# A change to a kernel

A Trainium2 kernel in Tile. Each change is traced through the code before it is run; then its result is given, and at the end why.

## The inputs

From the reference program:

~~~python
D_MODEL = 1024
BATCH = 1
SEQ = 2048
DEPTH = 1
D_PLE = 256
GRID_W = 64
D_NA = D_MODEL // 2
NA_HEADS = 8
NA_HEAD_DIM = D_NA // NA_HEADS
NA_WIN_H = 8
NA_WIN_W = 16
NA_QBLOCK_W = 16
NA_KBLOCK_W = 32
NA_BIAS_H = 2 * NA_WIN_H - 1
NA_BIAS_W = 2 * NA_WIN_W - 1
D_ML = D_MODEL - D_NA
ML_HEADS = 4
ML_HEAD_DIM = D_ML // ML_HEADS
ML_CONV = 5
ML_CHUNK = 128
N_GATES = 4 * ML_HEADS
D_IN = 3 * D_NA + 4 * D_ML + N_GATES
D_MIX = D_NA + D_ML
N_GROUPS = 4
EXPERTS_PER_GROUP = 8
N_EXPERTS = N_GROUPS * EXPERTS_PER_GROUP
TOP_K = 2
D_EXPERT = 512
MOE_BLOCK = 128
EPS = 1e-6
NEG_INF = -1e30
kernel_name = 'hybrid_na2d_mlstm_hmoe_encoder'
_drawn_inputs = setup_inputs
def setup_inputs(seed: int = 0) -> dict:
    key = jax.random.key(seed)
    ks = jax.random.split(key, 26)
    f32 = jnp.float32
    def nrm(k, shape, scale):
        return jax.random.normal(k, shape, f32) * scale
    def gain(k, shape):
        return 1.0 + nrm(k, shape, 0.02)
    f_bias = jnp.linspace(3.0, 6.0, ML_HEADS, dtype=f32)
    b_gate = jnp.concatenate([
        nrm(ks[2], (DEPTH, ML_HEADS), 0.1),
        f_bias + nrm(ks[3], (DEPTH, ML_HEADS), 0.1),
        nrm(ks[4], (DEPTH, ML_HEADS), 0.1),
        f_bias + nrm(ks[5], (DEPTH, ML_HEADS), 0.1)], axis=-1)
    return {
        'x': nrm(ks[0], (BATCH, SEQ, D_MODEL), 1.0),
        'p': nrm(ks[1], (DEPTH, BATCH, SEQ, D_PLE), 1.0),
        'w_in': nrm(ks[6], (DEPTH, D_MODEL, D_IN), D_MODEL ** -0.5),
        'b_gate': b_gate,
        'conv_w': nrm(ks[7], (DEPTH, ML_CONV, 2 * D_ML), ML_CONV ** -0.5),
        'conv_b': nrm(ks[8], (DEPTH, 2 * D_ML), 0.02),
        'rpb': nrm(ks[9], (DEPTH, NA_HEADS, NA_BIAS_H, NA_BIAS_W), 0.1),
        'g_na': gain(ks[10], (DEPTH, D_NA)),
        'g_ml': gain(ks[11], (DEPTH, D_ML)),
        'w_out': nrm(ks[12], (DEPTH, D_MIX, D_MODEL), D_MIX ** -0.5),
        'g_mix': gain(ks[13], (DEPTH, D_MODEL)),
        'g_moe': gain(ks[14], (DEPTH, D_MODEL)),
        'w_route_group': nrm(ks[15], (DEPTH, D_MODEL, N_GROUPS), D_MODEL ** -0.5),
        'b_route_group': nrm(ks[16], (DEPTH, N_GROUPS), 0.01),
        'w_route_expert': nrm(ks[17], (DEPTH, D_MODEL, N_EXPERTS), D_MODEL ** -0.5),
        'b_route_expert': nrm(ks[18], (DEPTH, N_EXPERTS), 0.01),
        'w_exp_gate': nrm(ks[19], (DEPTH, N_EXPERTS, D_MODEL, D_EXPERT), D_MODEL ** -0.5),
        'w_exp_up': nrm(ks[20], (DEPTH, N_EXPERTS, D_MODEL, D_EXPERT), D_MODEL ** -0.5),
        'w_exp_down': nrm(ks[21], (DEPTH, N_EXPERTS, D_EXPERT, D_MODEL), D_EXPERT ** -0.5),
        'g_ple': gain(ks[22], (DEPTH, D_MODEL)),
        'w_ple': nrm(ks[23], (DEPTH, D_PLE, D_MODEL), D_PLE ** -0.5),
        'w_ple_gate': nrm(ks[24], (DEPTH, D_MODEL, D_MODEL), D_MODEL ** -0.5),
        'g_final': gain(ks[25], (D_MODEL,)),
    }
def setup_inputs(seed=0):
    import zlib
    import numpy as np
    out = dict(_drawn_inputs(seed))
    spreads = {}
    factors = {'conv_b': 5.146,
     'g_na': 8.677,
     'g_ml': 16.028,
     'b_route_group': 29.642,
     'b_route_expert': 15.853,
     'g_ple': 64.0,
     'g_final': 7.855,
     'g_moe': 4.965}
    for name, (base, spread) in spreads.items():
        noise = np.random.default_rng([zlib.crc32(name.encode()), seed]).standard_normal(out[name].shape)
        drawn = base * np.exp(spread * noise) if base else spread * noise
        out[name] = jnp.asarray(drawn.astype(out[name].dtype))
    for name, factor in factors.items():
        out[name] = (out[name] * factor).astype(out[name].dtype)
    return out
~~~

## The kernel

This version passes the check below. Parts that the changes do not touch are left out, as marked.

~~~python
import math
from contextlib import ExitStack
import concourse.bass as bass
import concourse.tile as tile
from concourse import mybir
from concourse._compat import with_exitstack
F32 = mybir.dt.float32
R32 = mybir.dt.float32r
BF16 = mybir.dt.bfloat16
I32 = mybir.dt.int32
AF = mybir.ActivationFunctionType
OP = mybir.AluOpType
AX = mybir.AxisListType
PSUM = bass.MemoryType.PSUM
DRAM = bass.MemoryType.DRAM
S = 2048
D = 1024
EPS = 1e-6
NEG = -1e30
CONV = 5
def bcast_rows(ap, n, parts=128, off=0):
    return bass.AP(tensor=ap.tensor, offset=ap.offset + off, ap=[[0, parts], [1, n]])
# ... lines 23 to 29 left out
):
# ... lines 31 to 34 left out
    dpool = ctx.enter_context(tc.tile_pool(name="scratch", bufs=1, space=DRAM))
    cpool = ctx.enter_context(tc.tile_pool(name="consts", bufs=1))
    q_s = dpool.tile([8, 128, S], F32, name="q_s")
    kh_s = dpool.tile([8, 64, S], F32, name="kh_s")
    kl_s = dpool.tile([8, 64, S], F32, name="kl_s")
    v_s = dpool.tile([S, 512], F32, name="v_s")
    qk_s = dpool.tile([1024, S], F32, name="qk_s")
    vm_s = dpool.tile([S, 512], F32, name="vm_s")
    so_s = dpool.tile([S, 512], F32, name="so_s")
    N2, N3 = 10, 3
    NB = 32 + N2 + N3
    NOV = 26
    NT = NB + NOV
    y_s = dpool.tile([2 * S + NT * 128, D], F32, name="y_s")
    ji = cpool.tile([128, 128], I32, name="ji")
    nc.gpsimd.iota(ji, pattern=[[1, 128]], base=0, channel_multiplier=-1)
    ident = cpool.tile([128, 128], F32, name="ident")
    nc.vector.tensor_scalar(ident, ji, 0.0, None, op0=OP.is_equal)
    bg = cpool.tile([128, 16], F32, name="bg")
    nc.sync.dma_start(bg, bcast_rows(b_gate, 16))
    g_i = cpool.tile([128, 2, 4, 16], F32, name="g_i")
    g_f = cpool.tile([128, 2, 4, 16], F32, name="g_f")
    def tok(c):
        return slice(c * 128, c * 128 + 128)
    def rsqrt(pool, ss, n, w):
        v = pool.tile([128, w], F32, name="rs_v")
        nc.vector.tensor_scalar(v, ss, -0.5 / n, -0.5 * EPS, op0=OP.mult, op1=OP.add)
        ri = pool.tile([128, w], I32, name="rs_i")
        nc.vector.tensor_scalar(ri, v.bitcast(I32), 0x7fffffff, 1, op0=OP.bitwise_and, op1=OP.logical_shift_right)
        nc.vector.tensor_scalar(ri, ri, -1, 0x5f3759df - (1 << 22), op0=OP.mult, op1=OP.add)
        r = pool.tile([128, w], F32, name="rs_r")
        t = pool.tile([128, w], F32, name="rs_t")
# ... lines 67 to 76 left out
    def rms_scale(pool, src, n, sq):
        ss = pool.tile([128, 1], F32, name="ss")
        nc.scalar.activation(sq, src, AF.Square, accum_out=ss)
        return rsqrt(pool, ss, n, 1)
    def split(hi, lo, src, sc=1.0):
        nc.scalar.activation(hi, src, AF.Copy, scale=sc)
        if sc == 1.0:
            nc.vector.tensor_tensor(lo, src, hi.bitcast(F32), op=OP.subtract)
        else:
            nc.vector.scalar_tensor_tensor(lo, src, sc, hi.bitcast(F32), op0=OP.mult, op1=OP.subtract)
    def sb(stack, name, bufs, side=None):
        return stack.enter_context(tc.tile_pool(name=name, bufs=bufs, side=side, reuse_waits="tile"))
    def psb(stack, name, bufs, side=None):
        return stack.enter_context(tc.tile_pool(name=name, bufs=bufs, space=PSUM, side=side, reuse_waits="tile"))
    RW = 1088
    rp_s = dpool.tile([8, 128, RW], F32, name="rp_s")
    yn_s = dpool.tile([S, 512], F32, name="yn_s")
    nm_s = dpool.tile([128, 128], F32, name="nm_s")
    wi_s = dpool.tile([128, 128], F32, name="wi_s")
    kn_s = dpool.tile([S, 512], F32, name="kn_s")
    cb_s = dpool.tile([16, 128, 516], F32, name="cb_s")
    h_s = dpool.tile([S, D], F32, name="h_s")
    t_s = dpool.tile([S, D], F32, name="t_s")
    ple_s = dpool.tile([S, D], F32, name="ple_s")
    KC0 = (0, 8, 24, 32)
    CT = (0, 1, 1, 2)
    RB = ((0, 0, 12, 0), (8, 4, 16, -4), (16, 12, 16, -4), (24, 20, 12, -4))
    u_c = cpool.tile([128, 8, 16], F32, name="u_c")
    ws_c = cpool.tile([128, 8, 16], F32, name="ws_c")
    gd_c = cpool.tile([128, 8, 16], F32, name="gd_c")
    dcb = cpool.tile([128, 8, 16], F32, name="dcb")
    logit = cpool.tile([128, 16, 36], F32, name="logit")
    rev = cpool.tile([128, 128], F32, name="rev")
    ones = cpool.tile([128, 128], F32, name="ones")
    def gate_prep(gp, gps):
        j2 = gp.tile([128, 128], I32, name="j2", tag="g_b")
# ... lines 113 to 115 left out
        def T(nm, tag=None):
            return gp.tile([128, 128], F32, name=nm, tag=tag or nm)
        def P(shape):
            return gps.tile(shape, F32, name="gps", tag="mm")
        def local(src, nm):
            ps = P([128, 128])
            v = src.rearrange("p d h c -> p (d h c)")
            nc.tensor.matmul(ps[0:64], v[:, 0:64], ident, start=True, stop=True)
            nc.tensor.matmul(ps[64:128], v[:, 64:128], rev, start=True, stop=True)
            t = T(nm)
            nc.vector.tensor_copy(t, ps)
            return t
# ... lines 128 to 132 left out
        nc.scalar.activation(e, e, AF.Exp, scale=-1.0)
# ... lines 134 to 150 left out
        cm = gp.tile([128, 1], F32, name="g_cm")
# ... lines 152 to 158 left out
        row = gp.tile([1, 2, 8, 16], F32, name="g_row")
        nc.vector.tensor_copy(row.rearrange("p a b c -> p a (b c)"), pr)
        mrow = gp.tile([1, 8, 17], F32, name="g_mr")
# ... lines 162 to 164 left out
        mp_ = gp.tile([1, 8, 16], F32, name="g_mp")
# ... lines 166 to 170 left out
        mc = gp.tile([128, 1], F32, name="g_mc")
        nc.vector.tensor_copy(mc, pc)
        M = T("g_M", "g_e")
# ... lines 174 to 182 left out
        nc.scalar.activation(gd, gd, AF.Exp, scale=-1.0)
# ... lines 184 to 190 left out
        def turned(src):
            ps = P([128, 128])
            nc.tensor.transpose(ps, src, ident)
            t = gp.tile([128, 128], F32, name="g_t", bufs=2)
            nc.vector.tensor_copy(t, ps)
            return t
# ... lines 197 to 211 left out
    def na_phase(wk, psc):
        v_r = v_s.rearrange("(r c) d -> r c d", c=64)
        qhs, kls = [], []
        for i in range(2):
            qhs.append(wk.tile([128, 512], R32, name=f"qh{i}", bufs=1))
            kls.append(wk.tile([128, 1280], R32, name=f"kl{i}", bufs=1))
            nc.gpsimd.dma_start(qhs[i][64:128, :], na_hot[i])
        gna = wk.tile([128, 512], F32, name="gna", bufs=1)
# ... lines 220 to 223 left out
        def prep(u):
# ... lines 225 to 229 left out
            if h % 4 == 0 and j == 0:
                vL = []
                for rg in range(5):
                    r_ = K0 + 4 * rg
                    vL.append([])
                    for cb in range(4):
                        t = wk.tile([128, 256], F32, name="vL", tag="vL", bufs=22)
# ... lines 237 to 240 left out
            if h % 4 == 0:
                cur["o"] = dict(cur["o"])
                cur["o"][j] = wk.tile([128, 4, 256], F32, name="o_all", bufs=3)
            if j == 0:
                kd = wk.tile([128, 1280], R32, name="kd")
# ... lines 246 to 251 left out
                bt = wk.tile([128, 528], F32, name="bt")
# ... lines 253 to 256 left out
            qt = wk.tile([128, 512], R32, name="qt")
# ... lines 258 to 260 left out
            mn = wk.tile([128, 4], F32, name="mn", bufs=3)
            sm = wk.tile([128, 4], F32, name="sm", bufs=3)
            return cur["k"] + (cur["v"], cur["o"][j], qt, qh, mn, sm)
        def score(u, cb, t):
# ... lines 265 to 271 left out
            sc = psc.tile([128, 512], F32, name="sc")
# ... lines 273 to 276 left out
            pt = wk.tile([128, 512], F32, name="pt", tag="pt", bufs=3)
# ... lines 278 to 283 left out
        def turn_p(u, cb, pt):
            pr, hg, h, j = units[u]
            nch = RB[pr * 2 + j][2] // 4
            tp = psc.tile([128, 4, 128], F32, name="tp")
            for c in range(nch):
                nc.tensor.transpose(tp[:, c, :], pt[:, c * 128:(c + 1) * 128], ident)
            pT = wk.tile([128, 4, 128], F32, name="pT")
            if cb % 2:
                nc.vector.tensor_copy(pT[:, :nch, :], tp[:, :nch, :])
            else:
                nc.scalar.activation(pT[:, :nch, :], tp[:, :nch, :], AF.Copy)
            return pT
        def weigh_v(u, cb, pT, t, po):
# ... lines 297 to 305 left out
            if cb == 3:
                rs = wk.tile([128, 4, 1], F32, name="rs")
# ... lines 308 to 311 left out
        def steps():
            T = {0: prep(0)}
            P, Q, O = {}, {}, {}
            n = len(units) * 4
            for i in range(n + 2):
# ... lines 317 to 325 left out
                if 2 <= i:
                    u, cb = divmod(i - 2, 4)
                    if cb == 0:
                        O[u] = psc.tile([128, 4, 64], F32, name="po", bufs=1)
# ... lines 330 to 332 left out
        def finish(o_all, r0, hg):
            ss = wk.tile([128, 4, 4], F32, name="ss_o")
            for cp in range(2):
                sq = wk.tile([128, 8, 64], F32, name="sq_o", tag="pt", bufs=3)
# ... lines 337 to 350 left out
    FILL = 8 * 512
    def drain(g):
        for _ in g:
            pass
    def pull(g, n=1):
        for _ in range(n):
            if next(g, self_) is self_:
                return False
        return True
    self_ = object()
    wo = ExitStack()
    na = ExitStack()
    with ExitStack() as ph:
        apool = sb(ph, "a_act", 2)
        epool = sb(ph, "a_ev", 2)
        pmm = psb(ph, "a_mm", 3)
        gml = epool.tile([128, 512], F32, name="gml", bufs=1)
        cw = epool.tile([128, CONV, 8], F32, name="cw", bufs=1)
        cb_ = epool.tile([128, 8], F32, name="cb_", bufs=1)
        tail = epool.tile([128, 8, 4], F32, name="tail", bufs=1)
        wpools = []
        def load_w(c0, w, sc=1.0):
            wpool = wpools[-1]
            pieces = []
            for k0 in range(0, 8, 2):
                raw = wpool.tile([128, 2, w], F32, name="w_raw", tag="w_raw", bufs=3)
                nc.sync.dma_start(raw, w_in[k0 * 128:(k0 + 2) * 128, c0:c0 + w].rearrange("(k p) c -> p k c", p=128))
                hi = wpool.tile([128, 2, w], R32, name="w_hi", tag="w_hi")
                lo = wpool.tile([128, 2, w], R32, name="w_lo", tag="w_lo")
                split(hi, lo, raw, sc)
                pieces.append((hi, lo))
            return pieces
        aT = {}
        def norm_block(xpool, ptp, b):
            hi = apool.tile([128, 8, 512], R32, name="a_hi", tag="a_hi")
            lo = apool.tile([128, 8, 512], R32, name="a_lo", tag="a_lo")
            aT[b] = (hi, lo)
            for t in range(4):
                r0 = b * 512 + t * 128
                xt = xpool.tile([128, D], F32, name="xt")
                nc.sync.dma_start(xt, x[r0:r0 + 128, :])
                xn = xpool.tile([128, D], F32, name="xn")
                r = rms_scale(xpool, xt, D, xn)
                nc.vector.scalar_tensor_tensor(xn, xt, r, gm, op0=OP.mult, op1=OP.mult)
                for k0 in (0, 4):
                    tp = ptp.tile([128, 4, 128], F32, name="tp")
# ... lines 397 to 399 left out
        def group(ps, pairs):
            n = len(pairs)
            cols, c = 0, ps.shape[1]
            for i, (l_, r_) in enumerate(pairs):
                nc.tensor.matmul(ps, l_, r_, start=(i == 0), stop=(i == n - 1))
                cols += c
                if cols >= FILL and i < n - 1:
                    cols = 0
                    yield
        def col_group(W, ct, b):
            hi, lo = aT[b]
            ps = pmm.tile([128, 512], F32, name="mm")
            sl = slice(ct * 128, ct * 128 + 128)
            pairs = []
            for k in range(8):
                wh, wl = (w_[:, k % 2, sl] for w_ in W[k // 2])
                pairs += [(wh, hi[:, k, :]), (wh, lo[:, k, :]), (wl, hi[:, k, :])]
            yield from group(ps, pairs)
            return ps
        def row_group(W, w, b, t):
            hi, lo = aT[b]
            ps = pmm.tile([128, 512], F32, name="mm")
            sl = slice(t * 128, t * 128 + 128)
            pairs = []
            for k in range(8):
                wh, wl = (w_[:, k % 2, :w] for w_ in W[k // 2])
                pairs += [(hi[:, k, sl], wh), (hi[:, k, sl], wl), (lo[:, k, sl], wh)]
            yield from group(ps[:, :w], pairs)
            return ps
        def do_qk(W, u, b, pool, is_k):
            for ct in range(2):
                h0 = u * 4 + ct * 2
                ps = yield from col_group(W, ct, b)
                eh = pool.tile([128, 512], R32, name="eh")
                el = pool.tile([128, 512], R32, name="el")
# ... lines 435 to 447 left out
        def do_v(W, u, b):
            for t in range(4):
                ps = yield from row_group(W, 256, b, t)
                ev = epool.tile([128, 512], F32, name="ev")
                nc.scalar.activation(ev[:, :256], ps[:, :256], AF.Copy)
                r0 = b * 512 + t * 128
                nc.scalar.dma_start(v_s[r0:r0 + 128, u * 256:u * 256 + 256], ev[:, :256])
                yield
        def do_vog(W, u, b):
            c0 = u * 260
            for t in range(4):
                ps = yield from row_group(W, 260, b, t)
                ev = epool.tile([128, 512], F32, name="ev")
# ... lines 461 to 479 left out
        def do_mqk(W, u, b):
            for ct in range(2):
                c = u * 2 + ct
                z = epool.tile([128, 520], F32, name="z")
# ... lines 484 to 496 left out
                acc = epool.tile([128, 520], F32, name="acc")
# ... lines 498 to 509 left out
        with ExitStack() as p0:
# ... lines 511 to 513 left out
            gm = xpool.tile([128, D], F32, name="gm", bufs=1)
            nc.sync.dma_start(gm, bcast_rows(g_mix, D))
            def unit(kind, u):
                if kind == "q":
                    return load_w(u * 256, 256, 0.125), lambda W, b: do_qk(W, u, b, xpool, False)
                if kind == "k":
                    return load_w(512 + u * 256, 256), lambda W, b: do_qk(W, u, b, xpool, True)
                if kind == "v":
                    return load_w(1024 + u * 256, 256), lambda W, b: do_v(W, u, b)
                if kind == "g":
                    return load_w(2560 + u * 260, 260), lambda W, b: do_vog(W, u, b)
                return load_w(1536 + u * 256, 256), lambda W, b: do_mqk(W, u, b)
            def run(units, blocks):
                us = [unit(*u) for u in units]
                for b in blocks:
                    for W, f in us:
                        drain(f(W, b))
            def late(units, blocks):
                us = [unit(*units[0])]
                for i in range(len(units)):
                    if i + 1 < len(units):
                        us.append(unit(*units[i + 1]))
                    W, f = us[i]
                    for b in blocks:
                        yield from f(W, b)
# ... lines 539 to 547 left out
            rt = xpool.tile([8, 26, 32], F32, name="xt")
# ... lines 549 to 567 left out
        nas = na_phase(sb(na, "n_w", 2, "right"), psb(na, "n_sc", 2, "right"))
        with tc.manual_schedule(engines={mybir.EngineType.PE}):
            fill = late([("g", 3), ("g", 0), ("g", 1), ("g", 2)] + [("m", u) for u in (2, 3, 0, 1)], (2, 3))
            gate = gate_prep(gw, pmm)
            n = 0
            while pull(fill):
                pull(nas)
                if n >= 20:
                    pull(gate)
                n += 1
            drain(gate)
    if stop <= 2:
        return
    with ExitStack() as ph:
        lc = sb(ph, "l_c", 1)
        lw = sb(ph, "l_w", 2)
        pqk = psb(ph, "l_qk", 1)
        pst = psb(ph, "l_st", 2)
        mk = []
        for d, op in ((0, OP.is_lt), (1, OP.is_gt)):
            m = lc.tile([128, 1, 128], F32, name=f"mk{d}")
            nc.vector.tensor_scalar(m[:, 0, :], ji, 0.0, NEG, op0=op, op1=OP.mult)
            mk.append(m.to_broadcast([128, 4, 128]))
        gmo = lc.tile([128, D], F32, name="gmo")
        nc.sync.dma_start(gmo, bcast_rows(g_moe, D))
        wr = lc.tile([128, 8, 36], F32, name="wr")
# ... lines 594 to 596 left out
        def load_vm(c):
            v1 = lw.tile([128, 4, 129], F32, name="v1")
            nc.sync.dma_start(v1[:, :, 0:128], vm_s[tok(c), :].rearrange("p (h e) -> p h e", h=4))
            nc.vector.memset(v1[:, :, 128:129], 1.0)
            return v1
        def weigh(d, cc, v1):
            vw = lw.tile([128, 4, 129], F32, name="vw")
            wv = ws_c[:, d * 4:d * 4 + 4, cc:cc + 1]
            nc.gpsimd.tensor_tensor(vw, v1, wv.to_broadcast([128, 4, 129]), op=OP.mult)
            return vw
        def new_state(d, cc, C, Cn, kn, vw, hps=(0, 1)):
            for hp in hps:
                st = pst.tile([128, 2, 129], F32, name="st")
                for j in range(2):
                    h = hp * 2 + j
                    nc.tensor.matmul(st[:, j, :], kn[:, h, :], vw[:, h, :], start=True, stop=True)
                for j in range(2):
                    h = hp * 2 + j
                    nc.vector.scalar_tensor_tensor(Cn[:, h, :], C[:, h, :], dcb[:, d * 4 + h, cc:cc + 1], st[:, j, :],
                                                   op0=OP.mult, op1=OP.add)
        def state():
            return lw.tile([128, 4, 129], F32, name="Cn", tag="C", bufs=3)
        def zero_state():
            C = state()
            nc.vector.memset(C, 0.0)
            return C
        def back_load(c):
            kT = lw.tile([128, 4, 128], F32, name="kT")
            nc.sync.dma_start(kT, qv[:, 4:8, tok(c)])
            return kT, load_vm(c)
        def back_turn(c, kT):
            ps = pqk.tile([128, 4, 128], F32, name="qk")
            for h in range(4):
                nc.tensor.transpose(ps[:, h, :], kT[:, h, :], ident)
            kn = lw.tile([128, 4, 128], F32, name="kn")
            nc.scalar.activation(kn, ps, AF.Copy)
            nc.scalar.dma_start(kn_s[tok(c), :], kn.rearrange("p h e -> p (h e)"))
            return kn
        with tc.manual_schedule(engines={mybir.EngineType.PE}):
            C = zero_state()
            ld = {15: back_load(15)}
            kn = back_turn(15, ld[15][0])
            for c in range(15, -1, -1):
                pull(nas)
                nc.gpsimd.dma_start(cb_s[c], C.rearrange("p h e -> p (h e)"))
                if c:
                    ld[c - 1] = back_load(c - 1)
                    vw = weigh(1, 15 - c, ld[c][1])
                    kn2 = back_turn(c - 1, ld[c - 1][0])
                    pull(nas)
                    Cn = state()
                    new_state(1, 15 - c, C, Cn, kn, vw)
                    C, kn = Cn, kn2
            drain(nas)
        na.close()
        wopool = sb(wo, "wo", 2, "right")
        his, los = [], []
        for k in range(8):
            raw = lw.tile([128, D], F32, name="wo_raw", bufs=3)
            nc.sync.dma_start(raw, w_out[0, k * 128:(k + 1) * 128, :])
            hi = wopool.tile([128, D], R32, name="wo_hi", bufs=8)
            lo = wopool.tile([128, D], R32, name="wo_lo", bufs=8)
            split(hi, lo, raw)
            his.append(hi)
            los.append(lo)
        pnd = psb(ph, "l_nd", 2)
        pmm = psb(ph, "l_mm", 3)
        def scores(c):
            qT = lw.tile([128, 4, 128], F32, name="qT")
            nc.sync.dma_start(qT, qv[:, 0:4, tok(c)])
            kT = lw.tile([128, 4, 128], F32, name="kT")
            nc.sync.dma_start(kT, qv[:, 4:8, tok(c)])
            qk = pqk.tile([128, 4, 128], F32, name="qk")
            for h in range(4):
                nc.tensor.matmul(qk[:, h, :], kT[:, h, :], qT[:, h, :], start=True, stop=True)
            out_ = []
            for d in range(2):
                cc = c if d == 0 else 15 - c
                bc = lw.tile([128, 4, 128], F32, name="bc")
                nc.sync.dma_start(bc, bass.AP(tensor=nm_s.tensor, offset=nm_s.offset + (d * 64 + cc) * 128,
                                              ap=[[0, 128], [2048, 4], [1, 128]]))
                qw = lw.tile([128, 4, 128], F32, name="qw", bufs=4)
                nc.sync.dma_start(qw, bass.AP(tensor=wi_s.tensor, offset=wi_s.offset + (d * 64 + cc) * 128,
                                              ap=[[0, 128], [2048, 4], [1, 128]]))
                nc.gpsimd.tensor_tensor(bc, bc, mk[d], op=OP.add)
                nc.gpsimd.tensor_tensor(qw, qw, qT, op=OP.mult)
                E = lw.tile([128, 4, 128], F32, name="E", bufs=4)
                for h in range(4):
                    nc.scalar.activation(E[:, h, :], bc[:, h, :], AF.Exp, bias=u_c[:, d * 4 + h, cc:cc + 1])
                nc.vector.tensor_tensor(E, qk, E, op=OP.mult)
                out_.append((E, qw))
            v1 = load_vm(c)
            Cb = lw.tile([128, 4, 129], F32, name="Cb")
            nc.sync.dma_start(Cb, cb_s[c].rearrange("p (h e) -> p h e", h=4))
            kn = lw.tile([128, 4, 128], F32, name="kn")
            nc.sync.dma_start(kn, kn_s[tok(c), :].rearrange("p (h e) -> p h e", h=4))
            so = lw.tile([128, 4, 128], F32, name="so")
            nc.sync.dma_start(so, so_s[tok(c), :].rearrange("p (h e) -> p h e", h=4))
            return out_, v1, Cb, kn, so
        def mix(c, d, hf, Eq, v1, Cd):
            cc = c if d == 0 else 15 - c
            E, qw = Eq
            dn = lw.tile([128, 4], F32, name="dn")
            for hp_ in range(2):
                nd = pnd.tile([128, 2, 129], F32, name="nd", tag="nd")
                for j in range(2):
                    h = hp_ * 2 + j
                    nc.tensor.matmul(nd[:, j, :], E[:, h, :], v1[:, h, :], start=True, stop=False)
                    nc.tensor.matmul(nd[:, j, :], qw[:, h, :], Cd[:, h, :], start=False, stop=True)
                dv = dn[:, hp_ * 2:hp_ * 2 + 2]
                gv = gd_c[:, d * 4 + hp_ * 2:d * 4 + hp_ * 2 + 2, cc]
                nc.vector.scalar_tensor_tensor(dv, nd[:, :, 128], -1.0, gv, op0=OP.mult, op1=OP.max)
                nc.vector.tensor_tensor(dv, nd[:, :, 128], dv, op=OP.max)
                nc.vector.reciprocal(dv, dv)
                for j in range(2):
                    h = hp_ * 2 + j
                    src = nd[:, j, 0:128]
                    if d == 0:
                        nc.scalar.activation(hf[:, h, :], src, AF.Copy, scale=dn[:, h:h + 1])
                    else:
                        nc.vector.scalar_tensor_tensor(hf[:, h, :], src, dn[:, h:h + 1], hf[:, h, :],
                                                       op0=OP.mult, op1=OP.add)
        def head_norm(hf, so):
            ss = lw.tile([128, 4], F32, name="ss_m")
            sq = lw.tile([128, 128], F32, name="sq_m", bufs=1)
            for h in range(4):
                nc.scalar.activation(sq, hf[:, h, :], AF.Square, accum_out=ss[:, h:h + 1])
            r = rsqrt(lw, ss, 128, 4)
            for h in range(4):
                nc.vector.scalar_tensor_tensor(hf[:, h, :], hf[:, h, :], r[:, h:h + 1], so[:, h, :],
                                               op0=OP.mult, op1=OP.mult)
        def turn(c, hf):
            yn = lw.tile([128, 512], F32, name="yn")
            nc.sync.dma_start(yn, yn_s[tok(c), :])
            yh = lw.tile([128, 8, 128], R32, name="yh")
            yl = lw.tile([128, 8, 128], R32, name="yl")
            for k0 in (0, 4):
                ty = pmm.tile([128, 4, 128], F32, name="mm")
                for j in range(4):
                    src = yn[:, j * 128:j * 128 + 128] if k0 == 0 else hf[:, j, :]
                    nc.tensor.transpose(ty[:, j, :], src, ident)
                split(yh[:, k0:k0 + 4, :], yl[:, k0:k0 + 4, :], ty)
            return yh, yl
        def project(c2, yh, yl, hx):
            ps = pmm.tile([128, 512], F32, name="mm")
            cs = slice(c2 * 512, c2 * 512 + 512)
            m = 0
            for k in range(8):
                for a_, w_ in ((yh, his[k]), (yh, los[k]), (yl, his[k])):
                    nc.tensor.matmul(ps, a_[:, k, :], w_[:, cs], start=(m == 0), stop=(m == 23))
                    m += 1
            nc.vector.tensor_tensor(hx[:, cs], ps, hx[:, cs], op=OP.add)
        def norm_t(c, hx):
            nc.gpsimd.dma_start(h_s[tok(c), :], hx)
            tn = lw.tile([128, D], F32, name="tn")
            r = rms_scale(lw, hx, D, tn)
            nc.vector.scalar_tensor_tensor(tn, hx, r, gmo, op0=OP.mult, op1=OP.mult)
            nc.gpsimd.dma_start(t_s[tok(c), :], tn)
            return tn
        def turn_t(tn):
            tT = lw.tile([128, 8, 128], F32, name="tT", bufs=1)
            for k0 in (0, 4):
                tp = pmm.tile([128, 4, 128], F32, name="mm")
                for k in range(4):
                    nc.tensor.transpose(tp[:, k, :], tn[:, (k0 + k) * 128:(k0 + k + 1) * 128], ident)
                nc.scalar.activation(tT[:, k0:k0 + 4, :], tp, AF.Copy)
            return tT
        def route(c, tT):
            lg = pmm.tile([128, 36], F32, name="mm")
            for k in range(8):
                nc.tensor.matmul(lg, tT[:, k, :], wr[:, k, :], start=(k == 0), stop=(k == 7))
            nc.vector.tensor_copy(logit[:, c, :], lg)
        C = zero_state()
        s0, s1, s2, s3 = {}, {}, {}, {}
        with tc.manual_schedule(engines={mybir.EngineType.PE}):
            for i in range(20):
                c1, c2, c3, c4 = i - 1, i - 2, i - 3, i - 4
                if 0 <= c1 < 16:
                    Eqs, v1, Cb, kn, so = s0.pop(c1)
                    hf = lw.tile([128, 4, 128], F32, name="hf")
                    if c1 < 15:
                        vw = weigh(0, c1, v1)
                        Cn = state()
                        new_state(0, c1, C, Cn, kn, vw, (0,))
                    mix(c1, 0, hf, Eqs[0], v1, C)
                    if c1 < 15:
                        new_state(0, c1, C, Cn, kn, vw, (1,))
                        C = Cn
                    mix(c1, 1, hf, Eqs[1], v1, Cb)
                    head_norm(hf, so)
                    s1[c1] = hf
                if 0 <= c2 < 16:
                    s2[c2] = turn(c2, s1.pop(c2))
                if 0 <= c3 < 16:
                    yh, yl = s2.pop(c3)
                    hx = lw.tile([128, D], F32, name="hx")
                    nc.sync.dma_start(hx, x[tok(c3), :])
                    project(0, yh, yl, hx)
                if 0 <= c4 < 16:
                    tT = turn_t(s3.pop(c4))
                if i < 16:
                    s0[i] = scores(i)
                if 0 <= c3 < 16:
                    project(1, yh, yl, hx)
                    s3[c3] = norm_t(c3, hx)
                if 0 <= c4 < 16:
                    route(c4, tT)
    wo.close()
    if stop <= 3:
        return
    w1 = cpool.tile([128, 16], F32, name="w1")
    w2 = cpool.tile([128, 16], F32, name="w2")
    idx = cpool.tile([128, NT], I32, name="idx")
    dst = cpool.tile([128, NT], I32, name="dst")
    eid = cpool.tile([1, 32], I32, name="eid")
    oid = cpool.tile([1, NOV], I32, name="oid")
    novr = cpool.tile([1, 1], I32, name="novr")
    with ExitStack() as ph:
        pp = sb(ph, "p_w", 2, "right")
        pps = psb(ph, "p_ps", 2)
        rp = sb(ph, "r_w", 1, "right")
        rps = psb(ph, "r_ps", 1)
        def rt3(nm, n=32):
            return rp.tile([128, 16, n], F32, name=nm)
        def b3(ap, n):
            return ap.rearrange("p (c o) -> p c o", o=1).to_broadcast([128, 16, n])
        def be(ap, n=32):
            return ap.rearrange("p (o e) -> p o e", o=1).to_broadcast([128, 16, n])
        def tt(o, a, b_, op):
            nc.vector.tensor_tensor(o, a, b_, op=op)
        br = rp.tile([128, 36], F32, name="br")
        nc.sync.dma_start(br[:, 0:4], bcast_rows(b_route_group, 4))
        nc.sync.dma_start(br[:, 4:36], bcast_rows(b_route_expert, 32))
        io = rp.tile([128, 128], F32, name="io")
        nc.gpsimd.iota(io, pattern=[[1, 128]], base=0, channel_multiplier=0, allow_small_or_imprecise_dtypes=True)
        vcol = rp.tile([128, 32], F32, name="vcol")
        nc.gpsimd.iota(vcol, pattern=[[128, 32]], base=1, channel_multiplier=1, allow_small_or_imprecise_dtypes=True)
        dump = rp.tile([128, NT], F32, name="dump")
        nc.gpsimd.iota(dump, pattern=[[128, NT]], base=2 * S + 1, channel_multiplier=1,
                       allow_small_or_imprecise_dtypes=True)
        tri = rp.tile([128, 128], BF16, name="tri")
        nc.vector.tensor_scalar(tri, ji, 0.0, None, op0=OP.is_gt)
        oneb = rp.tile([128, 128], BF16, name="oneb")
# ... lines 840 to 844 left out
        def red(nm, src, op):
            o = rp.tile([128, 16], F32, name=nm)
            nc.vector.tensor_reduce(o, src, axis=AX.X, op=op)
            return o
        def first_max(nm, src, n):
            m = red(nm + "m", src, OP.max)
            eq = rt3(nm + "e", n)
            tt(eq, src, b3(m, n), OP.is_lt)
            nc.vector.scalar_tensor_tensor(eq, eq, 1000.0, be(io[:, 0:n], n), op0=OP.mult, op1=OP.add)
            ix = red(nm + "i", eq, OP.min)
            tt(eq, be(io[:, 0:n], n), b3(ix, n), OP.is_equal)
            return m, eq
# ... lines 857 to 868 left out
        oh = rp.tile([128, 16, 32], BF16, name="oh")
# ... lines 870 to 884 left out
        px = rps.tile([128, 16, 32], F32, name="px")
        nc.tensor.matmul(px.rearrange("p c e -> p (c e)"), tri, ohv, start=True, stop=True)
        tb = rps.tile([128, 16, 32], F32, name="tb")
        nc.tensor.matmul(tb.rearrange("p c e -> p (c e)"), oneb, ohv, start=True, stop=True)
        pre = rp.tile([128, 17, 32], F32, name="pre")
# ... lines 890 to 895 left out
        def r1(nm):
            return rp.tile([128, 32], F32, name=nm)
        key = r1("key")
        nc.vector.scalar_tensor_tensor(key, cnt, 32.0, io[:, 0:32], op0=OP.mult, op1=OP.subtract)
        cmpm = rp.tile([128, 32, 32], F32, name="cmpm")
# ... lines 901 to 918 left out
        ovi = rp.tile([128, 32], I32, name="ovi")
# ... lines 920 to 935 left out
        ecol = rp.tile([32, 2], F32, name="ecol")
# ... lines 937 to 939 left out
        def by_rank(col, row, op, hi_, o_):
            pc = rps.tile([32, 32], F32, name="pc")
            nc.tensor.matmul(pc[:, 0:1], row[0:1, :], ones[0:1, 0:1], start=True, stop=True)
            rc = rp.tile([32, 1], F32, name="rc", bufs=2)
            nc.vector.tensor_copy(rc, pc[:, 0:1])
            em = rp.tile([32, 32], F32, name="em", bufs=2)
            nc.vector.tensor_scalar(em, io[0:32, 0:32], rc, None, op0=op)
            pe_ = rps.tile([32, 32], F32, name="pc")
            nc.tensor.matmul(pe_[0:1, :], ecol[:, col:col + 1], em, start=True, stop=True)
            nc.vector.tensor_scalar(o_, pe_[0:1, 0:hi_], 31.0, None, op0=OP.min)
# ... lines 950 to 952 left out
        pix = rps.tile([128, NT], F32, name="pix")
        n = 0
        iom = io[:, 0:NT]
        for kk, o_ in enumerate((oh1, oh2)):
            tt(o_, o_, sl, OP.mult)
            sf = red(f"sf{kk}", o_, OP.add)
            bi = rp.tile([128, 16], I32, name=f"bi{kk}")
            nc.vector.tensor_copy(bi, sf)
            nc.vector.tensor_scalar(bi, bi, 7, None, op0=OP.arith_shift_right)
            bf = rp.tile([128, 16], F32, name=f"bf{kk}")
            nc.vector.tensor_copy(bf, bi)
            of = rp.tile([128, 16], F32, name=f"of{kk}")
            nc.vector.scalar_tensor_tensor(of, bf, -128.0, sf, op0=OP.mult, op1=OP.add)
            for c in range(16):
                oo = rp.tile([128, 128], F32, name="oo", bufs=3)
                nc.gpsimd.tensor_scalar(oo, io, of[:, c:c + 1], None, op0=OP.is_equal)
                ob = rp.tile([128, NT], F32, name="ob", bufs=3)
# ... lines 970 to 973 left out
        ixs = rp.tile([128, NT], F32, name="ixs")
# ... lines 975 to 980 left out
        wpr = pp.tile([128, 2, D], F32, name="wpr", bufs=1)
        nc.sync.dma_start(wpr, w_ple[0].rearrange("(k p) c -> p k c", p=128))
        wph = pp.tile([128, 2, D], R32, name="wph", bufs=1)
        wpl = pp.tile([128, 2, D], R32, name="wpl", bufs=1)
        split(wph, wpl, wpr)
        for c in range(16):
            pt = pp.tile([128, 256], F32, name="pt_p")
            nc.sync.dma_start(pt, p[0, 0, tok(c), :])
            tp = pps.tile([128, 2, 128], F32, name="ptp")
            for k in range(2):
                nc.tensor.transpose(tp[:, k, :], pt[:, k * 128:k * 128 + 128], ident)
            th = pp.tile([128, 2, 128], R32, name="pth")
            tl = pp.tile([128, 2, 128], R32, name="ptl")
            split(th, tl, tp)
            po = pp.tile([128, D], F32, name="po_p")
            for c2 in range(2):
                ps = pps.tile([128, 512], F32, name="pmm")
# ... lines 998 to 1007 left out
    with ExitStack() as ph:
        NPC = 14
        wp = ph.enter_context(tc.tile_pool(name="m_w", reuse_waits="tile", bufs=NPC))
        pgu = ph.enter_context(tc.tile_pool(name="m_gu", reuse_waits="tile", bufs=4, space=PSUM))
        ptr = ph.enter_context(tc.tile_pool(name="m_tr", reuse_waits="tile", bufs=2, space=PSUM))
        py = ph.enter_context(tc.tile_pool(name="m_y", reuse_waits="tile", bufs=2, space=PSUM))
        def piece(src):
            raw = wp.tile([128, D], F32, name="m_raw", tag="m_raw", bufs=4)
            nc.sync.dma_start(raw.rearrange("p (k c) -> p k c", k=src.shape[1]), src)
            hi = wp.tile([128, D], R32, name="m_hi", tag="m_hi")
            lo = wp.tile([128, D], R32, name="m_lo", tag="m_lo")
            split(hi, lo, raw)
            return hi, lo
        def expert(ev):
            out_ = []
            for w_, rows in ((w_exp_gate, 256), (w_exp_up, 256), (w_exp_down, 128)):
                out_.append([piece(w_[0, bass.ds(ev, 1), k * rows:(k + 1) * rows, :]
                                   .rearrange("o (k p) f -> p (o k) f", p=128)) for k in range(4)])
            return out_
        def transposed(pool, src, n, nm, bufs):
            hi = pool.tile([128, n, 128], R32, name=nm + "h", bufs=bufs)
            lo = pool.tile([128, n, 128], R32, name=nm + "l", bufs=bufs)
            for k0 in range(0, n, 4):
                tp = ptr.tile([128, 4, 128], F32, name="tr")
                for k in range(4):
                    nc.tensor.transpose(tp[:, k, :], src[:, (k0 + k) * 128:(k0 + k + 1) * 128], ident)
                split(hi[:, k0:k0 + 4, :], lo[:, k0:k0 + 4, :], tp)
            return hi, lo
        def prod(pairs, pieces, w, c0):
            per = D // w
            n = per * len(pieces)
            for q, (wh, wl) in enumerate(pieces):
                for ps, hi, lo in pairs:
                    for kk in range(per):
                        k = q * per + kk
                        o = kk * w + c0
                        for i, (a_, w_) in enumerate(((hi, wh), (hi, wl), (lo, wh))):
                            nc.tensor.matmul(ps, a_[:, k, :], w_[:, o:o + 512], start=(k == 0 and i == 0),
                                             stop=(k == n - 1 and i == 2))
        with tc.tile_pool(name="m_x", reuse_waits="tile", bufs=2) as mp:
            scat = []
            def blocks(weights, ixs_, dsts, again=False):
                xs = []
                for ix in ixs_:
                    xg = mp.tile([128, D], F32, name="xg", bufs=3)
# ... lines 1053 to 1055 left out
                gps_ = [(pgu.tile([128, 512], F32, name="gu"), xh, xl) for xh, xl in xs]
                prod(gps_, weights[0], 512, 0)
                hss = []
                for ps, _, _ in gps_:
                    hs = mp.tile([128, 512], F32, name="hs", bufs=3)
                    nc.scalar.activation(hs, ps, AF.Silu)
                    hss.append(hs)
                ups_ = [(pgu.tile([128, 512], F32, name="gu"), xh, xl) for xh, xl in xs]
                prod(ups_, weights[1], 512, 0)
                for hs, (ps, _, _), ds_ in zip(hss, ups_, dsts):
                    nc.vector.tensor_tensor(hs, ps, hs, op=OP.mult)
                    hh, hl = transposed(mp, hs, 4, "h", 2)
                    yo = mp.tile([128, D], F32, name="yo")
                    for c2 in range(2):
                        ps_y = py.tile([128, 512], F32, name="py")
# ... lines 1071 to 1079 left out
            with tc.For_i(0, nov) as j:
                oe = mp.tile([1, 1], I32, name="oe")
                nc.vector.tensor_copy(oe, oid[0:1, bass.ds(j, 1)])
                ov_ = nc.sync.value_load(oe[0:1, 0:1], min_val=0, max_val=31)
                ox = mp.tile([128, 1], I32, name="ox")
                nc.vector.tensor_copy(ox, idx[:, bass.ds(j + NB, 1)])
                od = mp.tile([128, 1], I32, name="od")
# ... lines 1087 to 1102 left out
        ep = ph.enter_context(tc.tile_pool(name="e_x", reuse_waits="tile", bufs=2))
        gpl = ep.tile([128, D], F32, name="gpl", bufs=1)
        nc.sync.dma_start(gpl, bcast_rows(g_ple, D))
        gfi = ep.tile([128, D], F32, name="gfi", bufs=1)
        nc.sync.dma_start(gfi, bcast_rows(g_final, D))
        wg = [piece(w_ple_gate[0, k * 128:k * 128 + 128, :].rearrange("(k p) f -> p k f", p=128)) for k in range(8)]
        def ple_in(c):
            h = ep.tile([128, D], F32, name="h2", bufs=3)
            nc.sync.dma_start(h, h_s[tok(c), :])
            pl = ep.tile([128, D], F32, name="pl")
            nc.sync.dma_start(pl, ple_s[tok(c), :])
            for r0, w_ in ((0, w1), (S, w2)):
                yg = ep.tile([128, D], F32, name="yg")
                nc.sync.dma_start(yg, y_s[r0 + c * 128:r0 + c * 128 + 128, :])
                nc.vector.scalar_tensor_tensor(h, yg, w_[:, c:c + 1], h, op0=OP.mult, op1=OP.add)
            n_ = ep.tile([128, D], F32, name="n2")
# ... lines 1119 to 1121 left out
        def ple_out(c, h, pl, nh, nl):
            n_ = ep.tile([128, D], F32, name="n3")
            for c2 in range(2):
                ps = pgu.tile([128, 512], F32, name="gu")
                prod([(ps, nh, nl)], wg, 1024, c2 * 512)
                cs = slice(c2 * 512, c2 * 512 + 512)
                nc.scalar.activation(n_[:, cs], ps, AF.Sigmoid)
            nc.vector.tensor_tensor(n_, n_, pl, op=OP.mult)
            nc.vector.tensor_tensor(h, h, n_, op=OP.add)
            r = rms_scale(ep, h, D, n_)
            nc.vector.scalar_tensor_tensor(n_, h, r, gfi, op0=OP.mult, op1=OP.mult)
            nc.gpsimd.dma_start(out[tok(c), :], n_)
# ... lines 1134 to 1139 left out
_INS = ['x', 'p', 'w_in', 'b_gate', 'conv_w', 'conv_b', 'rpb', 'g_na', 'g_ml', 'w_out', 'g_mix', 'g_moe',
# ... lines 1141 to 1161 left out
def host_arrays(inputs):
    import numpy as np
    arrays = {n: np.ascontiguousarray(inputs[n]) for n in _INS}
    arrays['na_hot'], arrays['na_bad'] = _na_consts()
    return arrays
def kernel(**inputs):
# ... lines 1168 to 1171 left out
    for name, a in host_arrays(inputs).items():
        arrays[f"in_{name}_dram"] = a
        args.append(nc.dram_tensor(f"in_{name}_dram", a.shape, mybir.dt.from_np(a.dtype), kind="ExternalInput").ap())
    args.append(nc.dram_tensor("out_0_dram", (1, S, D), F32, kind="ExternalOutput").ap())
# ... lines 1176 to 1180 left out
~~~

## The check

Each version is built for the chip and then run in the instruction-level simulator with its race detector on. The run must end, and the outputs must be finite and agree with the reference within bounds. A version can fail by a data race, a semaphore race, a deadlock, NaN or inf, wrong values, a read of memory that it has not written, or a refusal by the build. The simulator fills memory that was never written with NaN and refuses most reads of bytes that still belong to an earlier tile. Tile gives a tile its slot at its first write; tiles of one tag take their slots in the order in which the code first writes them, while other ready work may be reordered; a deadlock over slots is found when the kernel is built. The race detector takes semaphore waits and drains, with what follows from them, as order. Queue order serves between TensorE's matmuls and transposes, except in the row-tile case below; on another engine it does not order a compute instruction's write after an earlier compute instruction's read, whatever the distance. It also counts as data races, when nothing orders them, two engines on one PSUM bank and 32-partition quadrant, reads included; two matmuls from different row tiles of one tiling mode into one bank and quadrant; and two Pool instructions in which different Q7 cores both read or both write the same 16 partitions, the cores being counted from each operand's start partition. A wait on an engine's compute instruction covers its earlier compute instructions. Most reads of SBUF or PSUM bytes last written under another tensor's name are refused, padding included.

## Change 1, to the kernel above

~~~diff
--- before.py
+++ after.py
@@ -599,8 +599,12 @@
             nc.sync.dma_start(v1[:, :, 0:128], vm_s[tok(c), :].rearrange("p (h e) -> p h e", h=4))
             nc.vector.memset(v1[:, :, 128:129], 1.0)
             return v1
-        def weigh(d, cc, v1):
+        def weigh(d, cc, v1, act=False):
             vw = lw.tile([128, 4, 129], F32, name="vw")
+            if act:
+                for h in range(4):
+                    nc.scalar.activation(vw[:, h, :], v1[:, h, :], AF.Copy, scale=ws_c[:, d * 4 + h, cc:cc + 1])
+                return vw
             wv = ws_c[:, d * 4:d * 4 + 4, cc:cc + 1]
             nc.gpsimd.tensor_tensor(vw, v1, wv.to_broadcast([128, 4, 129]), op=OP.mult)
             return vw
@@ -632,35 +636,6 @@
             nc.scalar.activation(kn, ps, AF.Copy)
             nc.scalar.dma_start(kn_s[tok(c), :], kn.rearrange("p h e -> p (h e)"))
             return kn
-        with tc.manual_schedule(engines={mybir.EngineType.PE}):
-            C = zero_state()
-            ld = {15: back_load(15)}
-            kn = back_turn(15, ld[15][0])
-            for c in range(15, -1, -1):
-                pull(nas)
-                nc.gpsimd.dma_start(cb_s[c], C.rearrange("p h e -> p (h e)"))
-                if c:
-                    ld[c - 1] = back_load(c - 1)
-                    vw = weigh(1, 15 - c, ld[c][1])
-                    kn2 = back_turn(c - 1, ld[c - 1][0])
-                    pull(nas)
-                    Cn = state()
-                    new_state(1, 15 - c, C, Cn, kn, vw)
-                    C, kn = Cn, kn2
-            drain(nas)
-        na.close()
-        wopool = sb(wo, "wo", 2, "right")
-        his, los = [], []
-        for k in range(8):
-            raw = lw.tile([128, D], F32, name="wo_raw", bufs=3)
-            nc.sync.dma_start(raw, w_out[0, k * 128:(k + 1) * 128, :])
-            hi = wopool.tile([128, D], R32, name="wo_hi", bufs=8)
-            lo = wopool.tile([128, D], R32, name="wo_lo", bufs=8)
-            split(hi, lo, raw)
-            his.append(hi)
-            los.append(lo)
-        pnd = psb(ph, "l_nd", 2)
-        pmm = psb(ph, "l_mm", 3)
         def scores(c):
             qT = lw.tile([128, 4, 128], F32, name="qT")
             nc.sync.dma_start(qT, qv[:, 0:4, tok(c)])
@@ -685,6 +660,8 @@
                     nc.scalar.activation(E[:, h, :], bc[:, h, :], AF.Exp, bias=u_c[:, d * 4 + h, cc:cc + 1])
                 nc.vector.tensor_tensor(E, qk, E, op=OP.mult)
                 out_.append((E, qw))
+            return out_
+        def sides(c):
             v1 = load_vm(c)
             Cb = lw.tile([128, 4, 129], F32, name="Cb")
             nc.sync.dma_start(Cb, cb_s[c].rearrange("p (h e) -> p h e", h=4))
@@ -692,7 +669,40 @@
             nc.sync.dma_start(kn, kn_s[tok(c), :].rearrange("p (h e) -> p h e", h=4))
             so = lw.tile([128, 4, 128], F32, name="so")
             nc.sync.dma_start(so, so_s[tok(c), :].rearrange("p (h e) -> p h e", h=4))
-            return out_, v1, Cb, kn, so
+            return v1, Cb, kn, so
+        with tc.manual_schedule(engines={mybir.EngineType.PE}):
+            s0, s1, s2, s3 = {}, {}, {}, {}
+            C = zero_state()
+            ld = {15: back_load(15)}
+            kn = back_turn(15, ld[15][0])
+            for c in range(15, -1, -1):
+                pull(nas)
+                nc.gpsimd.dma_start(cb_s[c], C.rearrange("p h e -> p (h e)"))
+                if c:
+                    ld[c - 1] = back_load(c - 1)
+                    vw = weigh(1, 15 - c, ld[c][1], True)
+                    kn2 = back_turn(c - 1, ld[c - 1][0])
+                    pull(nas)
+                    Cn = state()
+                    new_state(1, 15 - c, C, Cn, kn, vw)
+                    C, kn = Cn, kn2
+                if c == 2:
+                    E0 = scores(0)
+            s0[0] = E0, sides(0)
+            drain(nas)
+        na.close()
+        wopool = sb(wo, "wo", 2, "right")
+        his, los = [], []
+        for k in range(8):
+            raw = lw.tile([128, D], F32, name="wo_raw", bufs=3)
+            nc.sync.dma_start(raw, w_out[0, k * 128:(k + 1) * 128, :])
+            hi = wopool.tile([128, D], R32, name="wo_hi", bufs=8)
+            lo = wopool.tile([128, D], R32, name="wo_lo", bufs=8)
+            split(hi, lo, raw)
+            his.append(hi)
+            los.append(lo)
+        pnd = psb(ph, "l_nd", 2)
+        pmm = psb(ph, "l_mm", 3)
         def mix(c, d, hf, Eq, v1, Cd):
             cc = c if d == 0 else 15 - c
             E, qw = Eq
@@ -767,12 +777,11 @@
                 nc.tensor.matmul(lg, tT[:, k, :], wr[:, k, :], start=(k == 0), stop=(k == 7))
             nc.vector.tensor_copy(logit[:, c, :], lg)
         C = zero_state()
-        s0, s1, s2, s3 = {}, {}, {}, {}
         with tc.manual_schedule(engines={mybir.EngineType.PE}):
-            for i in range(20):
+            for i in range(1, 20):
                 c1, c2, c3, c4 = i - 1, i - 2, i - 3, i - 4
                 if 0 <= c1 < 16:
-                    Eqs, v1, Cb, kn, so = s0.pop(c1)
+                    Eqs, (v1, Cb, kn, so) = s0.pop(c1)
                     hf = lw.tile([128, 4, 128], F32, name="hf")
                     if c1 < 15:
                         vw = weigh(0, c1, v1)
@@ -795,7 +804,7 @@
                 if 0 <= c4 < 16:
                     tT = turn_t(s3.pop(c4))
                 if i < 16:
-                    s0[i] = scores(i)
+                    s0[i] = scores(i), sides(i)
                 if 0 <= c3 < 16:
                     project(1, yh, yl, hx)
                     s3[c3] = norm_t(c3, hx)
~~~

### Trace

1. The diff, hunk by hunk.
 - `weigh` gains `act=False`. With it set, four ScalarE `activation(... AF.Copy, scale=ws_c[:, d * 4 + h, cc:cc + 1])` fill tile `vw` (`lw`, 2 slots).
 - The backward loop, `na.close()`, the `wopool` loads and the pools `pnd` and `pmm` are removed from before `scores`.
 - `scores(c)` now returns only `out_`. A new `sides(c)` makes `v1`, `Cb`, `kn`, `so`.
 - The backward loop returns after `sides`, with `weigh(..., True)`, `E0 = scores(0)` at `c == 2`, and `s0[0] = E0, sides(0)` before `drain(nas)`. The closing, weight and pool lines follow it.
 - `s0..s3` are created earlier, the forward loop is `range(1, 20)`, the unpack is nested, and `s0[i]` becomes a pair.

2. ScalarE `weigh`: values and operands. For d=1, c=15, cc=0: the old code took `ws_c[:, 4:8, 0:1]` broadcast over 129 columns. The new one takes `ws_c[:, 4 + h, 0:1]` for h=0..3, a [128,1] operand, over `v1[:, h, :]` of 129 columns. At c=8, cc=7; at c=1, cc=14. Column 128 of each head is 1.0 from `nc.vector.memset(v1[:, :, 128:129], 1.0)` and gets the same weight. The Trainium skill's "ScalarE: Activation LUTs" states `func(scale * in + bias)` with scale allowed as a [128,1] pointer operand. All operands lie in SBUF in fp32, and the four calls write all 516 columns. The product is the same.

3. Does moving the writer of `vw` lose an order? Both DMA and VectorE write `v1`, and ScalarE reads it; PE reads `vw` in `nc.tensor.matmul(st[:, j, :], kn[:, h, :], vw[:, h, :], ...)`. All are tile accesses, so Tile makes the waits RAW, and slot reuse waits for the PE readers. First `vw` uses: c=15 slot 0, c=14 slot 1, c=13 slot 0 after the matmuls of c=15. The first forward `vw` is written by Pool at i=1 as the 16th tile of the tag, after a release. No wait was carried by Pool order alone.

4. Names at the early call. `scores` now stands above the backward loop and uses `pqk`, `lw`, `mk`, `qv`, `u_c`, none from `pnd` or `pmm`. `mk` is built above it; `qv` is defined in left-out lines but `back_load`, also called in this phase, reads it. Are `nm_s`, `wi_s` and `u_c` written before c=2? They come from `gate_prep`, whose body is partly left out. `drain(gate)` finishes its issue before this phase begins. The raw `bass.AP(tensor=nm_s.tensor, ...)` names the same tensor as before, so the dependency goes with it. `qk_s` chunk 0 comes from the projections, ended by `while pull(fill)`.

5. PSUM while `na` is open. `pqk` has one "qk" slot, `pst` two "st" slots, the `n_sc` pool shows `sc` 2, `tp` 2, `po` 1: 1+2+5=8 banks, the full PSUM. `scores` adds no tag: its `qk` is [128,4,128] fp32, 2048 bytes, in the same slot. The order on the tag at c=2 is: transposes of chunk 1 from `back_turn(1, ...)`, read by `nc.scalar.activation(kn, ps, AF.Copy)`; then matmuls of `scores(0)`, read twice by `nc.vector.tensor_tensor(E, qk, E, op=OP.mult)`; then at c=1 the transposes of chunk 0.

6. Can that single slot close a cycle, with PE fixed to program order? The c=1 transposes wait for both E products. Those need Exp on ScalarE, which needs `bc` (DMA plus Pool add), and the `scores(0)` matmuls, already earlier on PE. None of `qT`, `bc`, `qw`, `E` has an earlier tile in `lw`; `E` has 4 slots and 2 are taken, `qw` likewise, `bc` exactly 2 for 2. Nothing in that chain waits on a later PE instruction. ScalarE and VectorE work of `nas` issued earlier depends on PE work issued earlier too. The slot drains.

7. `kT`, 2 slots. kT(15) slot 0, kT(14) slot 1, kT(13) slot 0, and so on; kT(2) slot 1, kT(1) slot 0. At c=2 the code writes kT(1), `back_turn(1)` reads it, then `scores(0)` takes slot 1, whose kT(2) was last read by `back_turn(2)` at c=3. At c=1 `back_load(0)` takes slot 0, whose kT(1) is finished. At i=1 `scores(1)` takes slot 1, read by the `scores(0)` matmuls already issued. No holder is still needed by something behind the waiter.

8. `v1`, 2 slots. At c=1, v1(0) replaces v1(2), while `weigh(1, 14, ld[1][1], True)` reads v1(1). `sides(0)` after the loop loads chunk 0 again in the slot of v1(1), released after those four activations, or in that of the unread v1(0), whichever was released first. `sides(1)` at i=1 takes the other of these two slots. `sides(2)` at i=2 takes the slot that `mix(0, ...)` read at i=1. All earlier readers are issued.

9. `kn`, 2 slots: after c=1, kn(1) has been used by `new_state`, and kn(0) is held only for its store to `kn_s`. `sides(0)` puts its load in the slot of kn(1) or of kn(0), reading `kn_s[tok(0)]`. Is that row written first? `back_turn(0, ...)` at c=1 stores it by `nc.scalar.dma_start(kn_s[tok(c), :], ...)`, earlier in code. Likewise `cb_s[0]` is stored at c=0 by `nc.gpsimd.dma_start(cb_s[c], ...)`, ahead of `sides(0)`. Had `sides` been called at c=2 both would be stale; it is called after the loop. Both DRAM reads follow their writers through tile dependencies.

10. State slots: tag "C" has 3. The backward pass makes one zero state and 15 `Cn`; the new zero state after `pmm` needs a slot whose reads ended backward. `sides(0)` makes no "C" tile, as `Cb` has its own tag. The rotation is unchanged.

11. SBUF while `na` is open. The new early tags are qT 4096, bc 4096, qw 8192, E 8192, Cb 4160, so 4096 bytes: 36832. With kT, kn, v1, vw, C (22752), these tags of `lw` come to about 58 KiB. The printed tiles of `n_w` come to about 79 KiB, constants and `lc` about 15 KiB, against about 208 KiB. Unseen `n_w` tiles would add to this. If the pool is instead sized once over all tags, its set of tags has not changed.

12. Held tiles across `na.close()`: E0, qw, v1, Cb, kn, so sit in `lw`, not in a right-side pool, so `wopool` takes over only `n_w` bytes, with `reuse_waits="tile"`. `pnd` and `pmm` open after `na.close()`, when five banks are free, and need 2+3.

13. Forward loop. Old i=0 did only `scores(0)`, as c1=-1 and the rest were negative. New i=1: `s0.pop(0)` gives `(E0, (v1, Cb, kn, so))`, which the nested unpack accepts; `Eqs[0]` and `Eqs[1]` are the (E, qw) pairs. i=8 pops 7 and makes 8. i=15 makes 15, i=16 pops it, i=19 does `route(15, ...)`. `E0` is bound, since c=2 lies in 15..0 and `if c == 2:` stands outside `if c:`. E and qw live at most as two chunks, 4 slots.

14. Pool and PE neighbours. The two Pool ops of `scores(0)` start all operands at partition 0 with 128 partitions, so each Q7 core stays on its own 16. The matmuls of `scores` contract 128 rows, so they use the full array beside the `nas` matmuls and write another bank. The VectorE readers of `qk` touch no bank that PE is writing, because of the slot wait.

15. Weighing: no fault follows from a printed line. The riskiest new access is the `scores(0)` use of the single "qk" slot between two `back_turn` calls under fixed PE order. It is closed by `nc.vector.tensor_tensor(E, qk, E, op=OP.mult)`, whose inputs all come from earlier work. Next is `sides(0)` reading `cb_s[0]` and `kn_s`, closed by its place after the loop. The forecast is that the run ends with matching outputs.

Verdict before the run: it passes the check (chance of passing: 88 in 100).

### Result

The version passed the check.

## Why change 1 passed

A near version produced NaN or inf:

~~~text
NonfiniteError: cb_s_81 has 66048 nan elements, 100%
~~~

From that version to this one:

~~~diff
--- before.py
+++ after.py
@@ -661,4 +661,6 @@
                 nc.vector.tensor_tensor(E, qk, E, op=OP.mult)
                 out_.append((E, qw))
+            return out_
+        def sides(c):
             v1 = load_vm(c)
             Cb = lw.tile([128, 4, 129], F32, name="Cb")
@@ -668,5 +670,5 @@
             so = lw.tile([128, 4, 128], F32, name="so")
             nc.sync.dma_start(so, so_s[tok(c), :].rearrange("p (h e) -> p h e", h=4))
-            return out_, v1, Cb, kn, so
+            return v1, Cb, kn, so
         with tc.manual_schedule(engines={mybir.EngineType.PE}):
             s0, s1, s2, s3 = {}, {}, {}, {}
@@ -686,5 +688,6 @@
                     C, kn = Cn, kn2
                 if c == 2:
-                    s0[0] = scores(0)
+                    E0 = scores(0)
+            s0[0] = E0, sides(0)
             drain(nas)
         na.close()
@@ -779,5 +782,5 @@
                 c1, c2, c3, c4 = i - 1, i - 2, i - 3, i - 4
                 if 0 <= c1 < 16:
-                    Eqs, v1, Cb, kn, so = s0.pop(c1)
+                    Eqs, (v1, Cb, kn, so) = s0.pop(c1)
                     hf = lw.tile([128, 4, 128], F32, name="hf")
                     if c1 < 15:
@@ -802,5 +805,5 @@
                     tT = turn_t(s3.pop(c4))
                 if i < 16:
-                    s0[i] = scores(i)
+                    s0[i] = scores(i), sides(i)
                 if 0 <= c3 < 16:
                     project(1, yh, yl, hx)
~~~

The easiest break is the early work for chunk 0. `cb_s[0]` is first stored at `c == 0` by `nc.gpsimd.dma_start(cb_s[c], ...)`, and its `kn_s` row at `c == 1` inside `back_turn(0, ...)`. Tile orders a read after writes that stand earlier in the code. It cannot wait for one that comes later. `scores(0)` at `c == 2` now touches neither tensor. The loads are in `sides(0)`, called after the loop by `s0[0] = E0, sides(0)`.

The near version ran `s0[0] = scores(0)` at `c == 2`, with the `Cb` and `kn` loads still inside `scores`. It read `cb_s[0]` two trips before its store. The message fits exactly: 66048 elements are 128 x 516, one whole chunk, all NaN, which is how the simulator fills unwritten memory. The `kn_s` row would also have been unwritten; not run, since the `cb_s` read comes first.

What does stay early is safe. The `qT` and `kT` loads, and the `nm_s` and `wi_s` rows, come from phases issued before this one. The single "qk" slot is freed by `nc.vector.tensor_tensor(E, qk, E, op=OP.mult)`, which needs no later TensorE work. The rule comes from the code order, and the message confirms it.

On a chip. No chip run of this version is shown, and a pass in the simulator leaves that open.

The trace in hindsight. Step 9 decided it: both DRAM reads follow their writers because `sides(0)` comes after the loop. Its words "both would be stale" are wrong: at `c == 2` neither row was written at all, and the near run shows NaN for `cb_s`. Step 11 says "36832", but its own terms add to 32832. Its "about 58 KiB" is 32832 + 22752 = 55584 bytes, 54.3 KiB. Step 14 speaks of "the two Pool ops" of `scores(0)`; the two `nc.gpsimd.tensor_tensor` lines run once for each of two directions, so there are four, all starting at partition 0, and its conclusion stands. Step 4 relied on left-out lines of `gate_prep` and on the unseen definition of `qv`, and step 11 on unseen `n_w` tiles. The pass settles the slot cycle of step 6 and the space.

To carry over. When a helper's call moves earlier across a loop that runs backward, check for each DRAM row it loads that the trip storing that row stands before the new call.
